# A change to a kernel

A Trainium2 kernel in raw Bass. Each change is traced through the code before it is run; then its result is given, and at the end why.

## The inputs

From the reference program:

~~~python
D_MODEL = 1024
BATCH = 1
SEQ = 128
DEPTH = 1
DEC_BATCH = 1
DEC_SEQ = 512
PAST_LEN = 256
GRID_W = 64
D_MIX = D_MODEL
N_MIXERS = 4
D_GROUP = D_MIX // N_MIXERS
MLSTM_HEADS = 4
MLSTM_DH = D_GROUP // MLSTM_HEADS
MLSTM_CHUNK = 64
GMLP_GROUPS = 4
GMLP_CHUNK = 128
GMLP_DG = D_GROUP // GMLP_GROUPS
POOL_WINDOWS = (2, 4, 8, 16)
POOL_DG = D_GROUP // len(POOL_WINDOWS)
CONV_W = 3
D_FF = 2816
FFN_CONV_W = 3
N_MOD = 6
N_GATE_COLS = 4 * MLSTM_HEADS
D_IN = 4 * D_GROUP + N_GATE_COLS + 2 * D_GROUP + D_GROUP + 3 * D_GROUP
EPS = 1e-6
POS_BASE = 10000.0
kernel_name = "hybrid_mlstm_gmlp_pool_conv_dit_step"
_drawn_inputs = setup_inputs
def setup_inputs(seed: int = 0) -> dict:
    key = jax.random.key(seed)
    ks = jax.random.split(key, 24)
    nrm = lambda k, s: jax.random.normal(k, s, jnp.float32)
    H = MLSTM_HEADS
    fg_base = jnp.linspace(3.0, 6.0, H, dtype=jnp.float32)
    zero_h = jnp.zeros((H,), jnp.float32)
    gate_base = jnp.stack([zero_h, fg_base, zero_h, fg_base], axis=0)
    return {
        "x_prompt": nrm(ks[0], (BATCH, SEQ, D_MODEL)),
        "x_sample": nrm(ks[1], (DEC_BATCH, DEC_SEQ, D_MODEL)),
        "state_C": 0.1 * nrm(ks[2], (DEC_BATCH, DEPTH, 2, H, MLSTM_DH, MLSTM_DH)),
        "state_n": 0.1 * nrm(ks[3], (DEC_BATCH, DEPTH, 2, H, MLSTM_DH)),
        "state_m": 0.5 * nrm(ks[4], (DEC_BATCH, DEPTH, 2, H)),
        "c": nrm(ks[5], (DEC_BATCH, D_MODEL)),
        "c_ctx": nrm(ks[6], (D_MODEL,)),
        "norm_g": 1.0 + 0.1 * nrm(ks[7], (DEPTH, 4, D_MODEL)),
        "ada_w": 0.5 * D_MODEL ** -0.5 * nrm(ks[8], (DEPTH, D_MODEL, N_MOD * D_MODEL)),
        "ada_b": 0.02 * nrm(ks[9], (DEPTH, N_MOD * D_MODEL)),
        "w_in": D_MODEL ** -0.5 * nrm(ks[10], (DEPTH, D_MODEL, D_IN)),
        "gate_b": gate_base[None] + 0.1 * nrm(ks[11], (DEPTH, 4, H)),
        "gmlp_ws": GMLP_CHUNK ** -0.5 * nrm(ks[12], (DEPTH, GMLP_GROUPS, GMLP_CHUNK, GMLP_CHUNK)),
        "gmlp_b": 1.0 + 0.1 * nrm(ks[13], (DEPTH, GMLP_GROUPS, GMLP_CHUNK)),
        "pool_w": POOL_DG ** -0.5 * nrm(ks[14], (DEPTH, len(POOL_WINDOWS), POOL_DG, POOL_DG)),
        "pool_scale": 1.0 + 0.1 * nrm(ks[15], (DEPTH, D_GROUP)),
        "conv_w": CONV_W ** -0.5 * nrm(ks[16], (DEPTH, CONV_W, D_GROUP)),
        "w_out": D_MIX ** -0.5 * nrm(ks[17], (DEPTH, D_MIX, D_MODEL)),
        "ffn_up": D_MODEL ** -0.5 * nrm(ks[18], (DEPTH, D_MODEL, 2 * D_FF)),
        "ffn_conv": FFN_CONV_W ** -0.5 * nrm(ks[19], (DEPTH, FFN_CONV_W, 2 * D_FF)),
        "ffn_down": D_FF ** -0.5 * nrm(ks[20], (DEPTH, D_FF, D_MODEL)),
    }
def setup_inputs(seed=0):
    import zlib
    import numpy as np
    out = dict(_drawn_inputs(seed))
    spreads = {}
    factors = {'state_C': 8.0, 'state_n': 5.874, 'state_m': 8.0, 'gmlp_b': 5.192, 'pool_scale': 6.499}
    for name, (base, spread) in spreads.items():
        noise = np.random.default_rng([zlib.crc32(name.encode()), seed]).standard_normal(out[name].shape)
        drawn = base * np.exp(spread * noise) if base else spread * noise
        out[name] = __import__('jax').numpy.asarray(drawn.astype(out[name].dtype))
    for name, factor in factors.items():
        out[name] = (out[name] * factor).astype(out[name].dtype)
    return out
~~~

## The kernel

This version passes the check below. Parts that the changes do not touch are left out, as marked.

~~~python
from contextlib import ExitStack
import concourse.bass as bass
from concourse import mybir
F32 = mybir.dt.float32
F32R = mybir.dt.float32r
BF16 = mybir.dt.bfloat16
ALU = mybir.AluOpType
ACT = mybir.ActivationFunctionType
P = 128
D = 1024
KC = D // P
TILES = 5
TOK = TILES * P
CTX = P
HALF = TOK // 2
HEADS, DH = 4, 64
NH = DH + 1
DG = 256
D_FF = 2816
FT = D_FF // P
EPS = 1e-6
NEG = -1e30
SLOT = 4 * (DG + 16)
RING = 4
AHEAD = 3
Q0, K0, V0, O0, G0, GU0, GV0, PZ0, CB0, CC0, CX0 = 0, 256, 512, 768, 1024, 1040, 1296, 1552, 1808, 2064, 2320
PADW, PC_, PS_ = 672, 8, 152
UPW = TOK + 4
AW = TOK + 2
HEAD_STEPS = [("pos", 0), ("xp", 1), ("xs", 0), ("xp", 2), ("xs", 1), ("xt", 0), ("xp", 3), ("xs", 2), ("xt", 1), ("ar", 0),
              ("ar", 1), ("xp", 4), ("xs", 3), ("xt", 2), ("ar", 2), ("ar", 3), ("ad", 0), ("xs", 4), ("xt", 3), ("consts", 0),
              ("ar", 4), ("ar", 5), ("rows", 0), ("xt", 4), ("split", 1), ("ar", 6), ("ar", 7), ("ad", 1), ("warm", 3),
              ("rows", 1), ("mod", 0), ("warm", 8), ("ar", 8), ("fa", 0), ("ar", 9), ("fa", 1), ("ar", 10), ("fb", 0),
              ("ar", 11), ("fb", 1), ("ad", 2), ("split", 3), ("fa", 2), ("fb", 2), ("ar", 12), ("fa", 3), ("ar", 13),
              ("rows", 2), ("fc", 0), ("ar", 14), ("fc", 1), ("ar", 15), ("ad", 3), ("fb", 3), ("rows", 3), ("mod", 1),
              ("fc", 2), ("fc", 3)]
HEAD_STEPS += [(kind, k) for k in range(4, 8) for kind in ("fa", "fb", "fc")]
FIRST = {"fa": ("q", 0), "fb": ("q", 1), "fc": ("k", 0)}
HEAD_UNITS = 16
STEP_PAIR = {("ad", 0): 3, ("rows", 0): 3, ("ad", 1): 3, ("rows", 1): 3, ("ad", 2): 3, ("rows", 2): 3, ("ad", 3): 3,
             ("rows", 3): 3, ("k", 0): 2, ("k", 1): 3, ("gi", 0): 2, ("gf", 0): 3, ("consts", 0): 2, ("consts", 1): 2, ("xt", 0): 2, ("xt", 1): 0, ("xt", 2): 2, ("xt", 3): 0,
             ("xt", 4): 1, ("mx", 0): 2, ("mx", 1): 3, ("ct", 0): 2}
ROUNDS = [("pz", 0), ("cc", 0), ("cx", 0), ("cb", 0), ("pz", 1), ("cc", 1), ("cx", 1), ("cb", 1), ("o", 0), ("o", 1)]
def mixer_rounds():
    steps = [("prep", 0), ("B", 0), ("ad", 4)]
    STEP_PAIR[("ad", 4)] = 1
    for i, tile in enumerate(ROUNDS[:9]):
# ... lines 48 to 60 stand in the diff
            STEP_PAIR[steps[-1]] = mine
    for s, pair in ((("ada", 5), 0), (("C", 9), None), (("o", 1), 1), (("ht", 0), 3)):
        steps.append(s)
# ... lines 64 to 73 stand in the diff
SCORE_SLOT = [0, 0, 1, 0, 1, 0, 0, 1, 0, 1]
def score_before(n):
    return max([m for m in range(n) if SCORE_SLOT[m] == SCORE_SLOT[n]], default=-1)
def score_fresh(n):
    m = score_before(n)
    return m < 0 or MUNITS[m][0] != MUNITS[n][0]
OUT_ORDER = [6, 2, 7, 3, 4, 5, 0, 1]
PASS_TILES = [(0, 1, 2), (3, 4)]
KEPT = 6
OUT_CHUNK = [list(range(KC)), list(range(KC - KEPT, KC)) + list(range(KC - KEPT))]
PASS_PAIR = {"out": {0: 2, 1: 0, 2: 1, 3: 2, 4: 3}, "down": {0: 0, 1: 1, 2: 2, 3: 3, 4: 0}}
def k_steps(half, count, last=2):
    return [("k", half, n) for n in range(count - last)] + [("k2", half, count - last)]
TAIL = 3
B_OUT, B_DOWN = k_steps(1, KC), k_steps(1, FT, TAIL)
A_OUT = k_steps(0, KC)
PLAN_OUT = (A_OUT[0:1] + [("ht", 1)] + A_OUT[1:2] + [("p2", 5)] + A_OUT[2:] + [("epi", 0), ("epi", 1)] + B_OUT[0:1] + [("nrm", 0), ("epi", 2)] + B_OUT[1:2]
            + [("nrm", 1), ("tr", 0)] + B_OUT[2:3] + [("nrm", 2)] + B_OUT[3:4] + [("tr", 1)] + B_OUT[4:5]
            + [("hi", 0), ("lo", 0), ("hi", 1), ("lo", 1)] + B_OUT[5:6] + [("tr", 2), ("hi", 2), ("lo", 2)]
            + B_OUT[6:] + [("epi", 3), ("epi", 4), ("nrm", 3), ("nrm", 4), ("uh", 0), ("uh", 1), ("tr", 3), ("hi", 3),
                           ("tr", 4), ("uh", 2), ("hi", 4), ("lo", 3), ("uh", 3), ("lo", 4)])
OUT_PAIR = {("out", "tr", 0): 0, ("out", "tr", 1): 1, ("out", "tr", 2): 0, ("out", "tr", 3): 2, ("out", "tr", 4): 3,
            ("out", "ht", 1): 3, ("out", "p2", 5): 3, ("down", "p2", 10): 3, ("down", "p2", 11): 3}
A_DOWN = k_steps(0, FT)
EARLY = 3
PLAN_DOWN = (A_DOWN[0:5] + [("ga", 10, 0)] + A_DOWN[5:7] + [("ga", 10, 1)] + A_DOWN[7:8] + [("ga", 10, 2)] + A_DOWN[8:10]
             + [("ga", 10, 3)] + A_DOWN[10:11] + [("ga", 11, 0)] + A_DOWN[11:13] + [("p2", 10), ("ga", 11, 1)] + A_DOWN[13:14]
             + [("ga", 11, 2)] + A_DOWN[14:16] + [("ga", 11, 3)] + A_DOWN[16:18] + [("p2", 11)] + A_DOWN[18:] + [("epi", 0)]
             + B_DOWN[0:1] + [("epi", 1)] + B_DOWN[1:2] + [("epi", 2)] + B_DOWN[2:] + [("epi", 3), ("epi", 4)])
def k_chunks(s):
    if s[0] == "k2":
        return list(range(s[2], s[2] + (TAIL if s == B_DOWN[-1] else 2)))
    return [s[2]]
def plan_units():
    units, upto = [], {}
    done_v = done_gv = False
    for s in PLAN:
        if s[0] == "ada":
            units += [("ada", s[1], q) for q in range(4)]
        elif s[0] == "ad":
            units += [("ad", s[1], q) for q in range(len(AD_BLOCKS[s[1]]))]
        elif s[0] in FEATURE:
            units.append(("ft", FEATURE[s[0]] + P * s[1]))
        elif s[0] == "v" and not done_v:
            units += [("vg", 0), ("vg", 1)]
            done_v = True
        elif s[0] == "gv" and not done_gv:
            units += [("gv", 0), ("gv", 1)]
            done_gv = True
        upto[s] = len(units)
    for s in PLAN_OUT:
# ... lines 125 to 128 left out
        elif s[0] == "ada":
            units += [("ada", s[1], q) for q in range(4)]
# ... lines 131 to 133 left out
    for s in PLAN_DOWN:
        if s[0] in ("k", "k2"):
            units += [("down", n) for n in k_chunks(s)]
        elif s[0] == "ga":
            units.append(s)
        upto[("down",) + s] = len(units)
    return units, upto, up0
def plan_pairs(loops):
    readers = {"v": 2, "gf": 2, "ct": 2, "tr": 2}
    nfilled, ndrained, out = [0] * 4, [0] * 4, {}
    before = [0] * 4
    def use(key, pair, n, beside=False):
# ... lines 146 to 151 left out
    for at_, s in enumerate(PLAN):
        if s[0] in ("prep", "B", "C", "xs", "pos", "mod", "split", "xp", "ar", "warm", "fa", "fb", "fc"):
            continue
        if s in STEP_PAIR:
            use(s, STEP_PAIR[s], readers.get(s[0], 1), s[0] in ("ad", "ada") and PLAN[at_ - 1][0] == "rows"
                or s[0] == "ad" and 0 < s[1] < 4)
            turn += int(s in (("k", 0), ("k", 1), ("gi", 0), ("gf", 0)))
            continue
        use(s, turn % 2, readers.get(s[0], 1))
        turn += 1
    for stage, plan in (("out", PLAN_OUT), ("down", PLAN_DOWN)):
# ... lines 163 to 167 left out
        for s in plan:
# ... lines 169 to 171 left out
            elif s[0] in ("tr", "ada", "p2", "ht"):
                use((stage,) + s, OUT_PAIR[(stage,) + s], readers.get(s[0], 1))
    return out
def hybrid_trunk_layer(nc, x_prompt, x_sample, state_C, state_n, state_m, c, c_ctx, norm_g, ada_w, ada_b, w_in,
# ... lines 176 to 194 left out
    with ExitStack() as ctx:
# ... lines 196 to 347 left out
        psQ_full = sem("psQ_full")
# ... lines 349 to 352 left out
        s_ready, qw_ready, kw_ready = sem("s_ready"), sem("qw_ready"), sem("kw_ready")
# ... lines 354 to 395 left out
        for n in range(HEAD_UNITS + RING, UP0):
            m, raws = n - RING, ("ad", "ada")
            lone = UNITS[n][:2] == ("ada", 4) and UNITS[n + RING][0] not in raws
            if UNITS[n][0] != "skip":
                lo_home[n] = UNITS[n][0] in raws and (lone or UNITS[m][0] in raws) and (
                    UNITS[n][:2] == ("ada", 5) or not lo_home[m])
# ... lines 402 to 422 left out
        def raw_unit(n):
            return UNITS[n][0] in ("ad", "ada", "ga")
# ... lines 425 to 448 left out
        for at_, (stage, s) in enumerate(ALL):
# ... lines 450 to 461 left out
            elif s[0] in ("ada", "ad"):
# ... lines 463 to 481 left out
        for at_, (stage, s) in enumerate(ALL):
# ... lines 483 to 489 left out
            while n < NU and n < UPTO[key] + AHEAD:
                users = [release.get(m) for m in (slot_before(n), same_home_before(n, True))] if is_split(n) and not in_h(n) else []
                if in_h(n) and at_ <= PLAN.index(("o", 1)):
# ... lines 493 to 497 left out
        for at_ in range(len(HEAD_STEPS)):
            goal[at_] = HEAD_UNITS + sum(at_ >= HEAD_STEPS.index(step) for step in (("split", 1), ("ad", 2), ("split", 3), ("mod", 1)))
        goal[PLAN.index(("C", 8))] = goal[PLAN.index(("C", 9))] = UPTO[("C", 9)] + 1
        goal[PLAN.index(("gf", 0))] = UPTO[("gf", 0)] + RING
# ... lines 502 to 543 left out
        def _(sp):
            def source(u):
                if u[0] in ("ada", "ga"):
                    _, p, q = u
                    return [(0, 2, 512, ada_v[:, 2 * q:2 * q + 2, 512 * p:512 * p + 512])]
                if u[0] == "ad":
                    b, n = AD_BLOCKS[u[1]][0], len(AD_BLOCKS[u[1]])
# ... lines 551 to 603 left out
            for w in range(4):
                later.append((BSB[DH * (w % 2):DH * (w % 2) + DH, w // 2, :], gmlp_b[0, w].partition_broadcast(DH)))
# ... lines 606 to 652 left out
        def _(pool):
# ... lines 654 to 741 left out
            for m, u in enumerate(MUNITS):
                if u in UPD:
                    state_keys(UPD.index(u))
# ... lines 745 to 781 left out
        def _(act):
# ... lines 783 to 817 left out
            def mix(s):
# ... lines 819 to 883 left out
                elif kind in ("cc", "pz"):
                    t = wait_filled(act, s)
                    act.wait_ge(pads_zero, 1)
                    if n:
                        if kind == "cc":
# ... lines 889 to 935 left out
            for at_, s in enumerate(PLAN_OUT, len(PLAN)):
                if s[0] in ("k", "k2"):
                    chunks_to(chunk_limit("out", s))
                split_to(early_hi.get(s, goal[at_]))
# ... lines 940 to 1016 left out
        def _(dve):
# ... lines 1018 to 1047 left out
            def shift_scale(s):
                t = wait_filled(dve, s)
                b, n = AD_BLOCKS[s[1]][0], len(AD_BLOCKS[s[1]])
# ... lines 1051 to 1068 left out
            def take_rows(key, width, reader, at_=512):
                t = wait_filled(dve, key)
                if order_p2:
                    wait_filled(dve, order_p2[-1])
                dve.tensor_copy(MODROW[:, 0:width], t[:, at_:at_ + width]).then_inc(drained[USE[key][0]], 1)
                order_p2.append(reader)
            def ada(key, p):
                take_rows(key, 512, {4: ("p2", 4), 5: ("out", "p2", 5)}[p])
            n_part = [0]
            def gate_part(p, q, u):
# ... lines 1079 to 1081 left out
                c0 = 512 * (p % 2)
                for k in range(2):
                    for group in range(2):
                        total, w = GATE[:, group, c0:c0 + 512], COND[:, 2 * q + k, group:group + 1]
# ... lines 1086 to 1094 left out
            def piece2(key, p):
                t = wait_filled(dve, key)
                n = (4, 5, 10, 11).index(p)
                dve.wait_ge(bg_in, 32 * (n + 1))
                c0 = 512 * (p % 2)
                for group in range(2):
                    last = dve.tensor_tensor(GATE[:, group, c0:c0 + 512], t[:, 512 * group:512 * group + 512],
                                             BG[:, 1, :], ALU.add)
                last.then_inc(drained[USE[key][0]], 1)
                wait_copied(dve, key)
                for group in range(2):
                    last = dve.tensor_tensor(GATE[:, group, c0:c0 + 512], GATE[:, group, c0:c0 + 512],
                                             BG[:, 0, :], ALU.mult)
                last.then_inc(bg_used, 1)
                dve.wait_ge(bg_used, n + 1)
            def gate_rows():
                dve.wait_ge(softplus, 1)
                link(dve.tensor_tensor(LF[:, :], NM[:, :], LF[:, :], ALU.subtract))
                dve.wait_ge(pool_made, made_all)
                spans = [(r, seg, d) for d, r in ((0, slice(0, 4)), (1, slice(32, 36)))
                         for seg in ((0, CTX), (CTX, TOK))]
                def run(t, r, seg, d):
                    v = t[r, seg[0]:seg[1]]
                    return v[:, ::-1] if d else v
                for r, seg, d in spans:
                    n = seg[1] - seg[0]
                    one = BIG1[r, 0:n]
                    last = dve.tensor_tensor_scan(run(BR, r, seg, d), one, run(LF, r, seg, d), 0.0, ALU.mult, ALU.add)
                link(last)
                wait_copied(dve, ("gi", 0))
                link(dve.tensor_tensor(AR[:, :], AR[:, :], BR[:, :], ALU.subtract))
                for r, seg, d in spans:
                    init = M0[r, :] if seg[0] else 0.0
                    a = run(AR, r, seg, d)
                    last = dve.tensor_tensor_scan(run(NM, r, seg, d), a, a, init, ALU.max, ALU.max)
                link(last)
                link(dve.tensor_scalar(NM[:, :], NM[:, :], -1.0, None, ALU.mult))
                for r, t in ((slice(0, 4), CTX - 1), (slice(32, 36), 0)):
                    dve.tensor_tensor(MS[r, :], BR[r, t:t + 1], NM[r, t:t + 1], ALU.subtract)
                dve.tensor_tensor(WR[:, :, 1, :], NM[:, :].rearrange("p (g n) -> p g n", g=TILES),
                                  BR[:, :].rearrange("p (g n) -> p g n", g=TILES), ALU.subtract)
                for d, r in ((0, slice(0, 4)), (1, slice(32, 36))):
                    for g in range(TILES):
                        if g:
                            first = g == (4 if d else 1)
                            t = P * (g + 1) if d else P * g - 1
                            s1, op = (M0[r, :], ALU.add) if first else (NM[r, t:t + 1], ALU.subtract)
                            dve.tensor_scalar(WR[r, g, 0, :], NM[r, cols(g)], s1, None, op)
                        t = P * g if d else P * g + P - 1
                        last = dve.tensor_scalar(LF[r, cols(g)], AR[r, cols(g)], NM[r, t:t + 1], None, ALU.add)
                last.then_inc(rows_ready, 1)
            def mix(s):
                kind, n = s
# ... lines 1148 to 1156 stand in the diff
                    piece2(s, n)
                elif kind == "xp":
                    dve.wait_ge(x_in[n], 16)
                    if n == 1:
                        dve.wait_ge(pos_full, 1)
                    c0 = 512 * ((n - 1) % 2)
                    dve.tensor_tensor(XS[n][:, 0:512], XS[n][:, 0:512], PAIR[(n - 1) // 2][:, c0:c0 + 512], ALU.add)\
                        .then_inc(x_pos, 1)
                elif kind == "xs":
                    if n == 0:
                        dve.wait_ge(x_in[0], 16)
                    else:
                        dve.wait_ge(x_pos, n)
                        dve.wait_ge(x_col, n)
                    dve.wait_ge(x_root, n + 1)
                    link(dve.reciprocal(STAT[:, 0, 2, n:n + 1], STAT[:, 0, 1, n:n + 1]))
                    if n >= 2:
                        wait_filled(dve, ("xt", n - 2))
                    dve.tensor_scalar(XN[:, n % 2, :], XS[n], STAT[:, 0, 2, n:n + 1], None, ALU.mult)\
                        .then_inc(x_normed, 1)
                elif kind == "consts":
                    t = wait_filled(dve, s)
                    if n == 0:
                        dve.tensor_copy(SCOL[:, :], t[:, 0:44])
                        dve.tensor_copy(BCOL[:, :], t[:, 44:92]).then_inc(drained[USE[s][0]], 1)
                        wait_copied(dve, s)
                        return
                    dve.tensor_copy(FW[:, :, :], t[:, 92:92 + 3 * 44].rearrange("p (k n) -> p k n", k=3))
                    dve.tensor_copy(WST[:, :, :], t[:, 512:1024].rearrange("p (g n) -> p g n", g=4))\
                        .then_inc(drained[USE[s][0]], 1)
                    wait_copied(dve, s)
                elif kind == "kt" and n == 0:
                    dve.wait_ge(pool_in, POOL_IN)
                    for d in range(2):
                        for h in range(HEADS):
                            o, j = DH * (h % 2), h // 2
                            last = dve.tensor_copy(CST[o:o + DH, d, j, NH * (h % 2) + DH:NH * (h % 2) + NH],
                                                   SCOL[o:o + DH, 40 + 2 * d + j:41 + 2 * d + j])
                    last.then_inc(n0_set, 1)
                elif kind == "v":
                    t = wait_filled(dve, s)
                    if n == 0:
                        dve.memset(V[:, :, :, DH:NH], 1.0)
                    wait_first_reader(dve, s)
                    dve.wait_ge(later_in, NLATER)
                    gb = GB[:, :].rearrange("p (d k h) -> p d k h", d=2, k=2)
                    for b, g in enumerate(range(2 * n, min(2 * n + 2, TILES))):
                        last = dve.tensor_tensor(
                            G2[:, g, :, :].rearrange("p k (d x) -> p d k x", d=2)[:, :, :, 0:HEADS],
# ... lines 1206 to 1209 left out
                    t = wait_filled(dve, s)
                    wait_first_reader(dve, s)
                    dve.tensor_scalar(NM[:, :], t[0:64, 0:TOK], 0.0, None, ALU.min).then_inc(drained[USE[s][0]], 1)
                    wait_copied(dve, s)
                    gate_rows()
                elif kind == "mx":
                    t = wait_filled(dve, s)
                    dve.tensor_tensor(SA[:, n, 0:TOK].rearrange("p (g n) -> p g n", g=TILES),
                                      t[:, 0:TOK].rearrange("p (g n) -> p g n", g=TILES),
                                      BSB[:, n:n + 1, :].to_broadcast([P, TILES, P]), ALU.add)\
                        .then_inc(drained[USE[s][0]], 1)
                elif kind == "gu":
                    t = wait_filled(dve, s)
                    wait_copied(dve, ("mx", n))
                    dve.tensor_tensor(Y[:, 2 + n, :].rearrange("p (h n) -> p h n", h=2), halves(t),
                                      SA[:, n, 0:TOK].rearrange("p (h n) -> p h n", h=2), ALU.mult)\
                        .then_inc(drained[USE[s][0]], 1)
                    if n == 1:
                        wait_copied(dve, ("gu", 0))
                        wait_copied(dve, s)
                        dve.memset(SA[:, :, :], 0.0).then_inc(pads_zero, 1)
                elif kind == "ct":
                    t = wait_filled(dve, s)
                    wait_first_reader(dve, s)
                    dve.tensor_copy(COLS[:, :, 0, :],
                                    t[:, 0:192 * TILES].rearrange("p (g k n) -> p g k n", g=TILES, k=3)[:, :, 0, :])\
                        .then_inc(drained[USE[s][0]], 1)
                    wait_copied(dve, s)
                elif kind == "prep":
                    g, d = MUNITS[n]
                    XE, WE, QW = XEB[n % 3], WEB[n % 3], QWB[n % 2]
                    dve.wait_ge(xe_in[n % 3], 16 * (n // 3 + 1))
                    for h in range(HEADS):
                        last = dve.scalar_tensor_tensor(out=XE[:, h, :], in0=XE[:, h, :],
                                                        scalar=COLS[:, g, 0, 32 * d + h:32 * d + h + 1],
                                                        in1=MASK[:, d, :], op0=ALU.add, op1=ALU.min)
                    last.then_inc(xe_ready, 1)
                    dve.wait_ge(we_in[n % 3], 32 * (n // 3 + 1))
                    if n > 1:
                        dve.wait_ge(psN_full, n - 1)
                    if g:
                        dve.tensor_tensor(QW[:, :, :], QK[:, 0:2, cols(g)], WE[:, :, :], ALU.mult)\
                            .then_inc(qw_ready, 1)
                elif kind == "B":
                    XE = XEB[n % 3]
                    dve.wait_ge(e_ready, n + 1)
                    dve.wait_ge(psQ_full, sum(score_fresh(m) for m in range(n + 1)))
                    c0 = 2 * P * SCORE_SLOT[n]
# ... lines 1258 to 1263 stand in the diff
                    dve.wait_ge(psN_full, n + 1)
                    if (g, d) in UPD:
                        dve.wait_ge(psC_full, UPD.index((g, d)) + 1)
                    top = num(n).rearrange("p (h n) -> p h n", h=HEADS)
                    below, least = top[:, :, DH], COLS[:, g, 1, 32 * d:32 * d + HEADS]
                    link(dve.scalar_tensor_tensor(out=DEN[:, :], in0=below, scalar=-1.0, in1=least,
                                                  op0=ALU.mult, op1=ALU.max))
                    link(dve.tensor_tensor(DEN[:, :], below, DEN[:, :], ALU.max))
                    link(dve.reciprocal(DEN[:, :], DEN[:, :]))
                    share = DEN[:, :].unsqueeze(2).to_broadcast([P, HEADS, DH])
                    out = HB[:, g, :].rearrange("p (h n) -> p h n", h=HEADS)
                    if second(n):
                        link(dve.tensor_tensor(HN[:, :, :], top[:, :, 0:DH], share, ALU.mult))
                        dve.tensor_tensor(out, out, HN[:, :, :], ALU.add).then_inc(n_read, 1)
                    else:
                        dve.tensor_tensor(out, top[:, :, 0:DH], share, ALU.mult).then_inc(n_read, 1)
                    dve.wait_ge(n_read, n + 1)
                    if (g, d) in UPD:
                        t = 0 if d else P - 1
                        for h in range(HEADS):
                            o, j = DH * (h % 2), h // 2
                            r = slice(o, o + DH)
                            own = slice(NH * (h % 2), NH * (h % 2) + NH)
                            upd = state_sum(n, j)[r, own]
                            if g == 0:
                                dve.tensor_copy(CSO[r, d, j, :], upd[:, 0:DH])
                                last = dve.tensor_copy(NS[r, d, j:j + 1], upd[:, DH:NH])
                            else:
                                last = dve.scalar_tensor_tensor(out=CST[r, d, j, own], in0=CST[r, d, j, own],
                                                                scalar=WE[r, j, t:t + 1], in1=upd,
                                                                op0=ALU.mult, op1=ALU.add)
                        last.then_inc(c_read, 1)
                        dve.wait_ge(c_read, UPD.index((g, d)) + 1)
                elif kind == "cx":
                    pool_edges(n)
                    t = wait_filled(dve, s)
                    wait_copied(dve, ("cc", n))
                    for a, b, o in pieces(PC_, PS_):
                        last = dve.tensor_tensor(SA[:, 0, o:o + b - a], t[:, a:b], SA[:, 0, o:o + b - a], ALU.mult)
                    last.then_inc(drained[USE[s][0]], 1)
                elif kind == "pl":
                    wait_copied(dve, ("cx", n))
                    dve.wait_ge(pooled, n + 1)
                    w = PADW - 2 * PC_
                    if n:
                        wait_copied(dve, ("cb", 0))
                    link(dve.tensor_scalar(SBb[:, 0:w], SA[:, 0, PC_ - 1:PC_ - 1 + w], SCOL[:, 32 + n:33 + n], None,
                                           ALU.mult))
# ... lines 1312 to 1334 left out
            def pool_sums(j):
                wait_copied(dve, ("pz", j))
                z = SA[:, 1, :]
                if j:
                    wait_copied(dve, ("cb", 0))
                link(dve.tensor_tensor(SBb[:, 1:PADW], z[:, 0:PADW - 1], z[:, 1:PADW], ALU.add))
                lo, hi = slice(0, 64), slice(64, P)
                a, b = 2, PADW - 1
                if j == 0:
                    link(dve.tensor_tensor(SCb[hi, a:b], SBb[hi, a - 1:b - 1], SBb[hi, a + 1:b + 1], ALU.add))
                else:
                    link(dve.tensor_tensor(SCb[:, a:b], SBb[:, a - 1:b - 1], SBb[:, a + 1:b + 1], ALU.add))
                    a, b = 4, PADW - 4
                    link(dve.tensor_tensor(SBb[:, a:b], SCb[:, a - 2:b - 2], SCb[:, a + 2:b + 2], ALU.add))
                    a, b = 8, PADW - 8
                    link(dve.tensor_tensor(SCb[hi, a:b], SBb[hi, a - 4:b - 4], SBb[hi, a + 4:b + 4], ALU.add))
# ... lines 1351 to 1390 left out
            for at_, s in enumerate(PLAN):
# ... lines 1392 to 1398 left out
                if at_ > PLAN.index(("mod", 0)):
# ... lines 1400 to 1421 left out
            for at_, s in enumerate(PLAN_OUT, len(PLAN)):
# ... lines 1423 to 1426 left out
                elif s[0] == "p2":
                    piece2(("out",) + s, s[1])
                split_to(early_lo.get(s, goal[at_]))
# ... lines 1430 to 1505 left out
                wait_copied(dve, keys[0])
                dve.tensor_tensor(X2[:, g, :], T2[:, :], X2[:, g, :], ALU.add).then_inc(x2_new, 1)
                wait_filled(dve, keys[1])
                dve.wait_ge(y_sq, 2 * TILES)
                dve.tensor_tensor(T3[:, 512:D], u[:, 512:D], GATE[:, 1, 512:D], ALU.mult).then_inc(tail_read, 1)
                dve.wait_ge(y_root, 2 * TILES)
                link(dve.reciprocal(STAT[:, 3, 2, h:h + 1], STAT[:, 3, 1, h:h + 1]))
                for part in range(2):
                    c = slice(512 * part, 512 * part + 512)
                    dve.wait_ge(tail_read, part + 1)
                    dve.scalar_tensor_tensor(out=X2[:, h, c], in0=T3[:, c], scalar=STAT[:, 3, 2, h:h + 1], in1=X2[:, h, c],
                                             op0=ALU.mult, op1=ALU.add).then_inc(tail_out, 1)
            for at_, s in enumerate(PLAN_DOWN, UP_STEP + 1):
                if s[0] in ("k", "k2"):
                    chunks_to(chunk_limit("down", s))
                split_to(goal[at_])
                if s[0] == "p2":
                    piece2(("down",) + s, s[1])
                elif s == ("epi", TILES - 2):
                    last_epilogues()
                elif s[0] == "epi" and s[1] < TILES - 2:
                    epilogue("down", s[1])
        @block.tensor
        def _(pe):
            def modulation_rows(key, first, n):
                t = wait_free(pe, key)
                w, per = P * n, KC // n
                for q in range(n):
                    if per * q % 4 == 0:
                        for m in range(q, q + max(1, 4 // per)):
                            wait_raw_in(pe, first + m)
                    for i in range(per):
                        k = per * q + i
                        o = 32 * (k % 4)
                        last = pe.matmul(t[o:o + 32, 512:512 + w], COND[:, k, :], raw_at(first + q)[:, w * i:w * i + w],
                                         start=k < 4, stop=k >= 4, skip_group_check=True)
                    last.then_inc(ada_used if q < n - 1 else filled[USE[key][0]], 1)
            def opening_rows(u):
                key, q, w = ("ad", u // 4), u % 4, 2 * P
                o_n = 512 + w * (u // 4 % 2)
                t = wait_free(pe, key) if q == 0 else PAIR[USE[key][0]]
                wait_raw_in(pe, u)
                for i in range(2):
                    for h in range(2):
                        o, c0 = 64 * i + 32 * h, 512 * i + w * h
                        last = pe.matmul(t[o:o + 32, o_n:o_n + w], COND[:, 2 * q + i, :], raw_at(u)[:, c0:c0 + w],
                                         start=q == 0, stop=q == 3, skip_group_check=True)
                last.then_inc(ada_used if q < 3 else filled[USE[key][0]], 1)
# ... lines 1554 to 1560 stand in the diff
                wait_copied(pe, row_key)
                t = wait_free(pe, key)
                for group in range(2):
                    last = pe.matmul(t[:, 512 * group:512 * group + 512], SEL[:, group, :], MODROW[:, :],
                                     start=True, stop=True)
                last.then_inc(filled[USE[key][0]], 1)
            def gate_total(key, p):
                pe.wait_ge(gate_sum, 16 * (p - 9))
                t = wait_free(pe, key)
                c0 = 512 * (p % 2)
                for group in range(2):
                    last = pe.matmul(t[:, 512 * group:512 * group + 512], ONES[:, :], GATE[:, group, c0:c0 + 512],
                                     start=True, stop=True)
                last.then_inc(filled[USE[key][0]], 1)
            def first_tile(s, k):
                u = UPTO[s] - 1
                pe.wait_ge(h_hi, k + 1)
                t = PAIR[USE[s][0]]
                if k == 0:
                    wait_free(pe, s)
                    pe.wait_ge(hi_split, splits_to[u + 1])
                slot = u % RING
                for n, (w, h) in enumerate(((WHI, Hhi), (WHI, Hlo), (WLO, Hhi))):
                    if n == 1:
                        pe.wait_ge(h_lo, k + 1)
                    if n == 2 and k == 0:
                        wait_split(pe, u)
                    for part in range(2):
                        last = pe.matmul(t[:, 512 * part:512 * part + HALF], w[:, slot, cols(k)],
                                         h[:, k, HALF * part:HALF * part + HALF],
                                         start=(k == 0 and n == 0), stop=(k == KC - 1 and n == 2))
                if k == KC - 1:
                    last.then_inc(filled[USE[s][0]], 1)
            def channel_tile(t, n_or_slot, part=(0, 1)):
                for k in range(KC):
                    for n, (w, h) in enumerate(((WHI, Hhi), (WHI, Hlo), (WLO, Hhi))):
                        for half in part:
                            last = pe.matmul(t[:, 512 * half:512 * half + HALF], w[:, n_or_slot, cols(k)],
                                             h[:, k, HALF * half:HALF * half + HALF],
                                             start=(k == 0 and n == 0), stop=(k == KC - 1 and n == 2))
                return last
            def late_weights(t, u):
                for n, (w, h) in enumerate(((WHI, Hhi), (WHI, Hlo), (WLO, Hhi))):
                    if n == 2:
                        wait_split(pe, u)
                    for k in range(KC):
                        pe.matmul(t[:, 0:HALF], w[:, u % RING, cols(k)], h[:, k, 0:HALF], start=(k == 0 and n == 0),
                                  stop=(k == KC - 1 and n == 2))
# ... lines 1609 to 1619 left out
            def mix(s):
                kind, n = s
                if kind == "ada":
# ... lines 1623 to 1625 left out
                elif kind == "ad" and n >= 4:
                    n = len(AD_BLOCKS[n])
                    modulation_rows(s, UPTO[s] - n, n)
                elif kind == "p2":
                    piece2(s, ("ada", n))
                elif kind == "rows":
# ... lines 1632 to 1680 left out
                elif kind == "gv":
                    u = UPTO[s] - 2
                    t = wait_free(pe, s)
                    wait_split(pe, u + 1)
                    for b, g in enumerate(range(0, 4) if n == 0 else [4]):
                        last = token_tile(t[:, DG * b:DG * b + DG], g, u, DG)
                    last.then_inc(filled[USE[s][0]], 1)
                elif kind in ("gi", "gf"):
                    for v in range(3):
                        wait_copied(pe, ("v", v))
                    t = wait_free(pe, s)
                    for g in range(TILES):
                        last = pe.transpose(t[0:64, cols(g)], G2[:, g, int(kind == "gf"), :], IDENT[:, :])
                    last.then_inc(filled[USE[s][0]], 1)
                elif kind == "kt":
                    for i in range(2):
                        wait_copied(pe, ("k", i))
                    t = wait_free(pe, s)
                    for b, g in enumerate(range(0, 4) if n == 0 else [4]):
                        for j in range(2):
                            last = pe.transpose(t[:, DG * b + P * j:DG * b + P * j + P], QK[:, 2 + j, cols(g)],
                                                IDENT[:, :])
                    last.then_inc(filled[USE[s][0]], 1)
                elif kind == "mx":
                    wait_copied(pe, ("gv", 0))
                    wait_copied(pe, ("gv", 1))
                    t = wait_free(pe, s)
                    for g in range(TILES):
                        for b in range(2):
                            w = 2 * n + b
                            last = pe.matmul(t[DH * b:DH * b + DH, cols(g)], GV[:, g, DH * w:DH * w + DH], WST[:, w, :],
                                             start=True, stop=True)
                    last.then_inc(filled[USE[s][0]], 1)
                elif kind == "ct":
                    pe.wait_ge(rows_ready, 1)
                    t = wait_free(pe, s)
                    for g in range(TILES):
                        for b, src in enumerate((AR[:, cols(g)], WR[:, g, 1, :], LF[:, cols(g)])):
                            o = 192 * g + 64 * b
                            last = pe.transpose(t[:, o:o + 64], src, IDENT[0:64, 0:64])
                    last.then_inc(filled[USE[s][0]], 1)
                elif kind == "B":
                    g, d = MUNITS[n]
                    if n == 0:
                        for key in ("xt", 3), ("xt", 4), ("mx", 0), ("mx", 1):
                            wait_copied(pe, key)
                        wait_copied(pe, ("ct", 0))
                        for i in range(2):
                            wait_copied(pe, ("q", i))
                    if not score_fresh(n):
                        return
                    m, c0 = score_before(n), 2 * P * SCORE_SLOT[n]
                    if m >= 0:
                        pe.wait_ge(s_ready, m + 1)
                    for j in range(2):
                        for b in range(2):
                            r = slice(DH * b, DH * b + DH)
                            last = pe.matmul(psQ[:, b, c0 + P * j:c0 + P * j + P], QK[r, 2 + j, cols(g)], QK[r, j, cols(g)],
                                             start=True, stop=True)
                    last.then_inc(psQ_full, 1)
                elif kind == "C":
                    g, d = MUNITS[n]
                    pe.wait_ge(s_ready, n + 1)
                    carry = g > 0
                    SS, QW = XEB[n % 3], QWB[n % 2]
                    if carry:
                        pe.wait_ge(qw_ready, CARRY.index((g, d)) + 1)
                        pe.wait_ge(n0_set, 1)
                    if states_before(n):
                        pe.wait_ge(c_read, states_before(n))
                    if n > 1:
                        pe.wait_ge(n_read, n - 1)
                    for j in range(2):
                        if carry:
                            pe.matmul(num(n)[:, 2 * NH * j:2 * NH * j + 2 * NH], QW[:, j, :], CST[:, d, j, :],
                                      start=True, stop=False, skip_group_check=True)
                        for h in (2 * j, 2 * j + 1):
                            last = pe.matmul(num(n)[:, NH * h:NH * h + NH], SS[:, h, :], V[:, g, h, :],
                                             start=not carry, stop=True, skip_group_check=True)
                    last.then_inc(psN_full, 1)
                    if (g, d) in UPD:
                        pe.wait_ge(kw_ready, UPD.index((g, d)) + 1)
                        if n:
                            pe.wait_ge(n_read, n)
                        for j in range(2):
                            last = pe.matmul(state_sum(n, j), KW[:, cols(j)],
                                             V[:, g, 2 * j:2 * j + 2, :].rearrange("p h n -> p (h n)"),
                                             start=True, stop=True, skip_group_check=True)
                        last.then_inc(psC_full, 1)
                elif kind == "ht":
                    pe.wait_ge(n_read, len(MUNITS))
                    t = wait_free(pe, s)
                    head_outputs(t, n).then_inc(filled[USE[s][0]], 1)
                elif kind == "pl":
                    pe.wait_ge(pooled, n + 1)
                    t = wait_free(pe, s)
                    for a, b, o in ((0, CTX, PC_), (512, 1024, PS_)):
                        last = pe.matmul(t[:, a:b], PWB[:, n, :], SA[:, 1, o:o + b - a], start=True, stop=True)
                    last.then_inc(filled[USE[s][0]], 1)
            for s in PLAN:
                if s == ("ar", 0):
                    pe.wait_ge(cond_silu, 1)
                mix(s)
            def chunk_tile(stage, half, k, b, columns=(0, 512)):
                m = chunk_at[(stage, half, k)]
# ... lines 1786 to 1795 left out
                for n, (a, w) in enumerate(((chunk_hi, hi_place), (chunk_lo, hi_place), (chunk_hi, lo_place))):
                    for c0 in columns:
                        last = pe.matmul(t[:, c0:c0 + 512], a(m, o, o + P), w(u)[:, c0:c0 + 512],
# ... lines 1799 to 1821 left out
            for s in PLAN_OUT:
# ... lines 1823 to 1827 left out
                elif s[0] == "p2":
                    piece2(("out",) + s, ("ada", s[1]))
# ... lines 1830 to 1856 left out
            for s in PLAN_DOWN:
                if s[0] in ("k", "k2"):
                    chunks("down", s)
                elif s[0] == "p2":
# ... lines 1861 to 1864 left out
def _shape_tables():
# ... lines 1866 to 1872 left out
    rows = emb((TOK - CTX) // grid_w)
# ... lines 1874 to 1883 left out
    return {"pos_row": np.ascontiguousarray(rows.reshape(TILES - 1, 2, 512).transpose(1, 0, 2)),
            "pos_col": emb(grid_w), "pool_edge": edge}
def kernel(**inputs):
# ... lines 1887 to 1893 left out
    for name in _INS + list(tables):
        a = _np.ascontiguousarray(inputs[name] if name in inputs else tables[name])
        arrays[f"in_{name}_dram"] = a
        args.append(nc.dram_tensor(f"in_{name}_dram", a.shape, _mybir.dt.from_np(a.dtype), kind="ExternalInput").ap())
    for i, shape in enumerate(_OUTS):
        args.append(nc.dram_tensor(f"out_{i}_dram", shape, _mybir.dt.float32, kind="ExternalOutput").ap())
# ... lines 1900 to 1902 left out
~~~

## The check

Each version is built for the chip and then run in the instruction-level simulator with its race detector on. The run must end, and the outputs must be finite and agree with the reference within bounds. A version can fail by a data race, a semaphore race, a deadlock, NaN or inf, wrong values, a read of memory that it has not written, or a refusal by the build. The simulator fills memory that was never written with NaN and refuses most reads of bytes that still belong to an earlier tile.

## Change 1, to the kernel above

~~~diff
--- before.py
+++ after.py
@@ -48,13 +48,10 @@
         mine, other = i % 2, (i + 1) % 2
         steps += [("prep", i + 1), tile, ("B", i + 1)]
         STEP_PAIR[tile] = mine
-        if i < 8:
-            steps.append(("rows", 4 + i))
-            steps.append(("ad", 5 + i) if i < 7 else ("ada", 4))
-            STEP_PAIR[steps[-2]] = STEP_PAIR[steps[-1]] = other
-        else:
-            steps.append(("p2", 4))
-            STEP_PAIR[("p2", 4)] = other
+        for s in {0: [("rows", 4), ("ad", 5)], 2: [("rows", 5), ("ad", 6)], 4: [("rows", 6), ("ad", 7)], 6: [("rows", 7)],
+                  7: [("ada", 4)], 8: [("p2", 4)]}.get(i, []):
+            steps.append(s)
+            STEP_PAIR[s] = other
         steps.append(("C", i))
         if tile[0] == "cx":
             steps.append(("pl", tile[1]))
@@ -64,10 +61,10 @@
         if pair is not None:
             STEP_PAIR[s] = pair
     return steps
-SUMS_BEHIND = {5 + ROUNDS.index(("cc", j)): j for j in range(2)}
+SUMS_BEHIND = {1 + ROUNDS.index(("cc", j)): j for j in range(2)}
 MIX_STEPS = [("q", 0), ("q", 1), ("k", 0), ("k", 1), ("consts", 1), ("v", 0), ("v", 1), ("v", 2), ("kt", 0), ("kt", 1), ("gi", 0),
              ("gf", 0), ("gv", 0), ("gv", 1), ("mx", 0), ("mx", 1), ("gu", 0), ("ct", 0), ("gu", 1)] + mixer_rounds()
-AD_BLOCKS = [range(4 * i, 4 * i + 4) for i in (0, 2, 1, 3)] + [range(24 + 2 * i, 26 + 2 * i) for i in range(8)]
+AD_BLOCKS = [range(4 * i, 4 * i + 4) for i in (0, 2, 1, 3)] + [range(24 + 4 * i, 28 + 4 * i) for i in range(4)]
 PLAN = HEAD_STEPS + MIX_STEPS
 FEATURE = {"q": Q0, "k": K0, "o": O0, "gu": GU0, "pz": PZ0, "cb": CB0, "cc": CC0, "cx": CX0}
 MUNITS = [(0, 0), (0, 1), (1, 0), (4, 1), (2, 0), (3, 1), (3, 0), (2, 1), (4, 0), (1, 1)]
@@ -1148,9 +1145,8 @@
                 if kind == "ada":
                     ada(s, n)
                 elif kind == "ad":
-                    take_rows(s, 2 * P, ("rows", n), 512 + 2 * P * (n % 2) if n < 4 else 512)
-                    if n in SUMS_BEHIND:
-                        pool_sums(SUMS_BEHIND[n])
+                    w = 2 * P if n < 4 else P * len(AD_BLOCKS[n])
+                    take_rows(s, w, ("rows", n), 512 + w * (n % 2) if n < 4 else 512)
                 elif kind == "rows":
                     shift_scale(s)
                 elif kind == "p2":
@@ -1258,6 +1254,8 @@
                     S = XE[:, :, :].rearrange("p (j b) n -> p b j n", b=2)
                     dve.tensor_tensor(S, S, psQ[:, :, c0:c0 + 2 * P].rearrange("p b (j n) -> p b j n", j=2), ALU.mult)\
                         .then_inc(s_ready, 1)
+                    if n in SUMS_BEHIND:
+                        pool_sums(SUMS_BEHIND[n])
                 elif kind == "C":
                     g, d = MUNITS[n]
                     WE = WEB[n % 3]
@@ -1554,7 +1552,7 @@
             def columns(s):
                 wait_copied(pe, ("ad", s[1]))
                 t = wait_free(pe, s)
-                for m in range(2):
+                for m in range(2 if s[1] < 4 else len(AD_BLOCKS[s[1]])):
                     last = pe.transpose(t[:, cols(m)], MODROW[:, cols(m)], IDENT[:, :])
                 last.then_inc(filled[USE[s][0]], 1)
             def piece2(key, row_key):
~~~

### Trace

1. The diff, hunk by hunk:
   - `mixer_rounds`: the rows and ad steps go from one set per round to `rows` 4..7 and `ad` 5..7 at rounds 0, 2, 4, 6, with `ada` 4 at round 7 and `p2` 4 at round 8. Touches the PSUM pair choice in `STEP_PAIR`.
   - `SUMS_BEHIND`: keys change from `5 + index` to `1 + index`.
   - `AD_BLOCKS`: the late blocks go from eight of two chunks to four of four chunks. Touches weight units, the ring and the modulation row width.
   - DVE `ad`: the copied width becomes `P * len(AD_BLOCKS[n])`, and the `pool_sums` call leaves.
   - DVE `B`: `pool_sums` arrives after the score product.
   - PE `columns`: four transposes for late blocks. Touches bank 0 of the pair.

2. Units and coverage. The old late blocks were chunks 24..39 in eight twos; the new ones are 24-27, 28-31, 32-35 and 36-39. `units += [("ad", s[1], q) for q in range(len(AD_BLOCKS[s[1]]))]` gives 8·2 = 16 before and 4·4 = 16 now. The total is unchanged, so `UP0` and later indices do not shift. Every `ad` 4..7 and every `rows` 4..7 appears once: `ad` 4 before the loop, `ad` 5, 6, 7 at i = 0, 2, 4, `rows` 4..7 at 0, 2, 4, 6.

3. `modulation_rows` with n = 4: `w, per = P * n, KC // n` is 512 and 2. At q = 0, `per * q % 4` is 0 and m covers units 0 and 1; q = 1 gives 2, no wait; q = 2 waits for units 2 and 3; q = 3 needs none. k runs 0..7, o = 0, 32, 64, 96 twice. The raw slice is `[512*i : 512*i+512]`, i = 0, 1, inside 1024 columns. Output is `t[o:o+32, 512:1024]`, exactly one bank. Are accumulation groups cleared wrongly? k = 0..3 start on four different quadrants, and k = 4..7 accumulate on them. The Trainium skill's PSUM page makes a start clear one bank for the quadrants written, so each start touches only its own quadrant. Closed.

4. DMA layout. `source` reads `b, n` from `AD_BLOCKS`; the rest is left out. The opening blocks already have n = 4, and `opening_rows` reads two k chunks of 512 columns per unit (`512 * i + w * h`, w = 256). That layout is what `w * i` reads with w = 512, so the form with n = 4 is already in use.

5. `take_rows` copies `t[:, 512:1024]` into `MODROW[:, 0:512]`. Is MODROW wide enough? `ada` already copies 512, and `piece2` uses all of `MODROW[:, :]` for a 512-column output. It fits. For n < 4, w = 256 and the offset is `512 + 256 * (n % 2)`, as before. Is MODROW overwritten while PE reads it? `wait_filled(dve, order_p2[-1])` holds each copy until the previous reader finishes: `ad` 5 after `rows` 4, `ad` 6 after `rows` 5, `ada` 4 after `rows` 7, `ada` 5 after `p2` 4. Closed.

6. `columns` for late rows: m = 0..3 write `t[:, 0:512]`, bank 0, after `wait_copied(pe, ("ad", s[1]))`. The neighbour `ad` n+1 writes columns 512:1024, bank 1 of the same pair. DVE reading bank 0 while PE writes bank 1 is two banks, so no PSUM collision. Opening rows still take two.

7. Pairs. At i = 0, 2, 4 `other` is 1, so `rows` 4, 5, 6 and `ad` 5, 6, 7 use pair 1, and `ad` follows `rows` directly, which keeps the `beside` flag. `rows` 7 at i = 6 takes pair 1. `ada` 4 at i = 7 takes pair 0, but its predecessor in PLAN is now `("B", 8)`, not `rows`, so `beside` becomes False. Is that a hang? It then uses the ordinary `wait_free` path. `cx` 1 on pair 0 at i = 6 is drained by a DVE step earlier in the plan. `ad` 4 takes the same ordinary path already. `cc` 1 on pair 1 at i = 5 needs `rows` 6 and `ad` 7 drained, both earlier on DVE. No cycle appears.

8. Ring. The order is `gu` 1 = 25, `ad` 4 = 26-29, `pz` 0 = 30, `ad` 5 = 31-34, `cc` 0 = 35, `cx` 0 = 36, `ad` 6 = 37-40, `cb` 0 = 41, `pz` 1 = 42, `ad` 7 = 43-46, `cc` 1 = 47, `cx` 1 = 48, `cb` 1 = 49, `ada` 4 = 50-53, `o` 0 = 54, `ada` 5 = 55-58, `o` 1 = 59. `lo_home`: 26-29 False (22..25 are not raw); 31, 32, 33 True (27-29 raw and hi); 34 False (30 is not raw); 37 False (33 is lo); 38 True; 39, 40 False; 43, 44 True; 45, 46 False; 50 True (`lone`, and 46 is not lo); 51-53 False; 55-57 True; 58 False.

9. Could a load wait for a later step? Unit 34 reuses slot 2 after `pz` 0 (30), which PE finishes before `ad` 5. Unit 35 (slot 3) follows 31, consumed in `ad` 5 before `cc` 0. Unit 46 follows `pz` 1 = 42, used before `ad` 7. Each dependence points backwards in PLAN. The goal loop consults `release` and `same_home_before` generically; its printed part has no constant of two units, and the release bodies are left out.

10. `ada_used` count: each late block now posts three (q = 0, 1, 2) and one `filled`, instead of one and one. The waiter arithmetic is under `elif s[0] in ("ada", "ad")`, left out. Opening blocks and `ada` steps already post three per step, so a four-unit count exists there.

11. `pool_sums`. New keys are 1 + 1 = 2 and 1 + 5 = 6. B 2 stands in round 1 after `cc` 0, and B 6 in round 5 after `cc` 1. The old calls were at `ad` 6 and `ad` 10, also rounds 1 and 5, directly after B and rows. So the calls keep their rounds. Had the old offset stayed, key 10 would never be met by B; that does not arise.

12. Does `pool_sums` in B hang or race? For j = 0 it waits for `pz` 0 drained (round 0). For j = 1 it waits for `pz` 1 (round 4) and `cb` 0 (round 3), all earlier. The score product's `s_ready` increment precedes it, so PE's C step is not held. SBb and SCb differ from XE and psQ. Reuse of SBb for j = 1 against `pl` 0 is behind `wait_copied(dve, ("cb", 0))`, inside the function. The name `pool_sums` is bound before the DVE PLAN loop calls `mix`. Closed.

13. `shift_scale`: it takes `b, n` from `AD_BLOCKS`, then its body is left out. Formerly n = 4 meant the opening layout (two transposes, partials at 64i + 32h) and n = 2 the late one. Now n = 4 occurs for both. Whether the body separates them by `s[1]` or by n cannot be settled from the printed lines, and no printed line shows a fault.

14. Weighing: order, banks, widths, units and pool sums all close. The riskiest new access is the 512-column write of MODROW by a late `ad`, closed by `wait_filled(dve, order_p2[-1])` and the existing 512-column `ada` copy. The remaining doubt is the unseen `shift_scale` body, where a fault would show as wrong values. The forecast is a pass.

Verdict before the run: it passes the check (chance of passing: 70 in 100).

### Result

The version failed with a data race.

~~~text
PsumBankConflict: PSUM bank conflict (core 0): PE WRITE(PAIR2) and the earlier DVE READ(PAIR2) both use PSUM bank 4, partitions 0-31, and nothing orders them: the earlier instruction is DVE instruction #161 and engine PE is only synchronized with DVE instructions through #155.
Prior Instruction I-1844 : DVE TensorTensor wait:S[psQ_full]>=2 out=[dt.float32@SS_80_set:[[512, 128], [128, 2], [256, 2], [1, 128]]] in=[dt.float32@SS_80_set:[[512, 128], [128, 2], [256, 2], [1, 128]], dt.float32@PAIR2_set+256:[[1024, 128], [512, 2], [1, 256]]] op=AluOpType.mult  update:S[s_ready]++1
Current Instruction I-4167 :  PE Matmult wait:S[s_ready]>=2 out=[dt.float32@PAIR2_set:[[1024, 128], [1, 128]]] in=[dt.float32@QK_70_set+512:[[2560, 64], [1, 128]], dt.float32@QK_70_set+1792:[[2560, 64], [1, 128]]] start_tensor_calc=True stop_tensor_calc=True tile_size=(64, 128) tile_position=(0, 0) 
~~~

## Why change 1 failed

Another version passed the same check. Against the failing version:

~~~diff
--- before.py
+++ after.py
@@ -1727,9 +1727,9 @@
                             wait_copied(pe, ("q", i))
                     if not score_fresh(n):
                         return
-                    m, c0 = score_before(n), 2 * P * SCORE_SLOT[n]
-                    if m >= 0:
-                        pe.wait_ge(s_ready, m + 1)
+                    c0 = 2 * P * SCORE_SLOT[n]
+                    if n:
+                        pe.wait_ge(s_ready, n)
                     for j in range(2):
                         for b in range(2):
                             r = slice(DH * b, DH * b + DH)
~~~

The message decides the order; the PSUM rule is the Trainium skill's. DVE #161 (I-1844) waits `psQ_full` >= 2, so it is unit 2's score product; it reads slot 1 (`PAIR2_set+256`). The PE matmult I-4167 waits `s_ready` >= 2 and writes `PAIR2` at offset 0: that is unit 3, slot 0. With `SCORE_SLOT` = 0, 0, 1, 0, `score_before(3)` is 1, so `pe.wait_ge(s_ready, m + 1)` waits only for unit 1's product. The slots are different columns of the same bank 4.

In the passing kernel, round 1 held `rows` 5 and `ad` 6 on pair 0. `cx` 0, also on pair 0 and ahead of PE's B 3, likely had to wait for that `ad` 6 copy, which follows unit 2's product on DVE. The change leaves round 1 with neither step, so that indirect order goes.

`pe.wait_ge(s_ready, n)` makes unit 3 wait for 3, hence for every earlier product. This is a cure, not a silencing. A chip is exposed too: the skill reports `PSUM_COLLISION` and wrong reads for a TensorE write and a VectorE read overlapping in one bank and quadrant, even at disjoint columns (not run).

The trace in hindsight. No step visited PE's B. Step 6 tested bank sharing only for the modulation pair ("two banks, so no PSUM collision"), and step 12 dismissed `psQ` as different from the pool buffers. Step 7 traced the pairs solely for cycles: it noted that `cc` 1 needs `rows` 6 and `ad` 7 drained, but not that such drains also order PE behind DVE's score products, nor which rounds lose them. No step asked whether moving steps could remove a wait that PE relied on, so the statement in step 14 that order and banks "all close" was false.

Placing the new rounds beside `SCORE_SLOT` would have shown it: no `rows` or `ad` in round 1, `cx` 0's previous pair 0 user is `pz` 0, and B 3 waits for `s_ready` 2 only. By the same reading B 5 waits for 4 while unit 4's product needs 5, and round 3 has no `rows` or `ad` either (not run). The unit, ring and width counts in steps 2, 3 and 8 hold, and the `shift_scale` doubt of step 13 was not the reported failure.

To carry over. When steps are moved out of some rounds, list the pair-reuse waits that vanish there, and check that every PE write to a shared PSUM bank still follows the latest DVE read of any column of it, not just of its own slot.
